# A change to a kernel

A Trainium2 kernel in raw Bass. Each change is traced through the code before it is run; then its result is given, and at the end why.

## The inputs

From the reference program:

~~~python
D_MODEL = 1024
BATCH = 1
SEQ = 256
DEPTH = 2
HEAD_DIM = 64
GROUP_HEADS = 4
GROUP_WIDTH = GROUP_HEADS * HEAD_DIM
N_GROUPS = 4
MIX_WIDTH = N_GROUPS * GROUP_WIDTH
ROPE_THETA = 10000.0
EPS = 1e-6
Q_BLOCK = 128
NEG = -1e30
MLA_Q_RANK = 192
MLA_KV_RANK = 128
MLA_NOPE = 64
MLA_ROPE = 32
MLA_V = 64
MLA_QK = MLA_NOPE + MLA_ROPE
SWA_KV_HEADS = 2
WINDOW = 128
MOBA_BLOCK = 256
MOBA_TOPK = 3
D_FF = 2816
CONV_WIDTH = 3
PLE_DIM = 256
SB_COLS = 3 * GROUP_WIDTH
MLA_COLS = MLA_Q_RANK + MLA_KV_RANK + MLA_ROPE
SWA_COLS = GROUP_WIDTH + 2 * SWA_KV_HEADS * HEAD_DIM
MOBA_COLS = 3 * GROUP_WIDTH
OFF_SB = 0
OFF_MLA = OFF_SB + SB_COLS
OFF_SWA = OFF_MLA + MLA_COLS
OFF_MOBA = OFF_SWA + SWA_COLS
N_IN = OFF_MOBA + MOBA_COLS
kernel_name = 'hybrid_parallel_head_groups_block'
_drawn_inputs = setup_inputs
def setup_inputs(seed: int = 0) -> dict:
    key = jax.random.key(seed)
    ks = jax.random.split(key, 32)
    f32 = jnp.float32
    def nrm(k, shape, fan_in):
        return jax.random.normal(k, shape, f32) * (fan_in ** -0.5)
    def gain(k, shape):
        return 1.0 + 0.05 * jax.random.normal(k, shape, f32)
    L = DEPTH
    return {
        'x': jax.random.normal(ks[0], (BATCH, SEQ, D_MODEL), f32),
        'p': jax.random.normal(ks[1], (DEPTH, BATCH, SEQ, PLE_DIM), f32),
        'positions': jnp.tile(jnp.arange(SEQ, dtype=jnp.int32)[None, :], (BATCH, 1)),
        'attn_norm': gain(ks[2], (L, D_MODEL)),
        'w_in': nrm(ks[3], (L, D_MODEL, N_IN), D_MODEL),
        'mla_q_norm': gain(ks[4], (L, MLA_Q_RANK)),
        'mla_w_uq': nrm(ks[5], (L, MLA_Q_RANK, GROUP_HEADS * MLA_QK), MLA_Q_RANK),
        'mla_kv_norm': gain(ks[6], (L, MLA_KV_RANK)),
        'mla_w_ukv': nrm(ks[7], (L, MLA_KV_RANK, GROUP_HEADS * (MLA_NOPE + MLA_V)), MLA_KV_RANK),
        'mla_q_gain': gain(ks[8], (L, MLA_QK)),
        'mla_k_gain': gain(ks[9], (L, MLA_QK)),
        'swa_q_gain': gain(ks[10], (L, HEAD_DIM)),
        'swa_k_gain': gain(ks[11], (L, HEAD_DIM)),
        'swa_sinks': 0.5 * jax.random.normal(ks[12], (L, GROUP_HEADS), f32),
        'moba_q_gain': gain(ks[13], (L, HEAD_DIM)),
        'moba_k_gain': gain(ks[14], (L, HEAD_DIM)),
        'group_norm': gain(ks[15], (L, MIX_WIDTH)),
        'w_o': nrm(ks[16], (L, MIX_WIDTH, D_MODEL), MIX_WIDTH * 2 * DEPTH),
        'ffn_norm': gain(ks[17], (L, D_MODEL)),
        'w_up': nrm(ks[18], (L, D_MODEL, 2 * D_FF), D_MODEL),
        'conv_w': nrm(ks[19], (L, CONV_WIDTH, 2 * D_FF), CONV_WIDTH),
        'conv_b': 0.01 * jax.random.normal(ks[20], (L, 2 * D_FF), f32),
        'w_down': nrm(ks[21], (L, D_FF, D_MODEL), D_FF * 2 * DEPTH),
        'ple_proj': nrm(ks[22], (L, PLE_DIM, D_MODEL), PLE_DIM * 2 * DEPTH),
        'ple_gate': nrm(ks[23], (L, D_MODEL, D_MODEL), D_MODEL),
    }
def setup_inputs(seed=0):
    import zlib
    import numpy as np
    out = dict(_drawn_inputs(seed))
    spreads = {}
    factors = {'mla_q_norm': 4.667,
     'mla_q_gain': 4.278,
     'mla_k_gain': 4.526,
     'swa_q_gain': 4.066,
     'swa_k_gain': 4.485,
     'swa_sinks': 64.0,
     'moba_q_gain': 4.8,
     'moba_k_gain': 4.567,
     'conv_b': 8.0}
    for name, (base, spread) in spreads.items():
        noise = np.random.default_rng([zlib.crc32(name.encode()), seed]).standard_normal(out[name].shape)
        drawn = base * np.exp(spread * noise) if base else spread * noise
        out[name] = __import__('jax').numpy.asarray(drawn.astype(out[name].dtype))
    for name, factor in factors.items():
        out[name] = (out[name] * factor).astype(out[name].dtype)
    return out
~~~

## The kernel

This version passes the check below. Parts that the changes do not touch are left out, as marked.

~~~python
from contextlib import ExitStack
import numpy as np
import concourse.bass as bass
from concourse import mybir
F32 = mybir.dt.float32
F32R = mybir.dt.float32r
BF16 = mybir.dt.bfloat16
I32 = mybir.dt.int32
ALU = mybir.AluOpType
ACT = mybir.ActivationFunctionType
AX = mybir.AxisListType
P = 128
D = 1024
SEQ = 256
DEPTH = 2
TT = SEQ // P
KT = D // P
# ... lines 18 to 23 left out
QR, KVR = 192, 128
NOPE, PE_DIM = 64, 32
QK = NOPE + PE_DIM
DFF = 2816
FT = DFF // P
PLE = 256
# ... lines 30 to 55 left out
STEPS = FT // 2
# ... lines 57 to 87 left out
NB = _cols(8)
# ... lines 89 to 93 left out
GROUP_ORDER = [SB, MLA, MOBA, SWA]
PER_LAYER = {
# ... lines 96 to 109 stand in the diff
}
PAIRED = (0, 2, 1, 3)
GROUPED = (0, 1, 2, 3)
EVEN_ODD = ((slice(0, HD), slice(0, H, 2)), (slice(HD, P), slice(1, H, 2)))
# ... lines 114 to 117 left out
AT_START, AT_MIDDLE, AT_GATE = (4, 5, 6, 7), (4, 6, 5, 7), (4, 5, 6, 7)
PROJ_BANKS = (4, 6, 5, 7)
def part_heads(order, part):
    if part == 1:
# ... lines 122 to 129 stand in the diff
        def sem(name):
            return ctx.enter_context(nc.semaphore(name))
# ... lines 132 to 137 left out
        hT = sb("hT", [P, KT, SEQ])
# ... lines 139 to 142 left out
        pT = sb("pT", [P, 2, SEQ])
        ng = sb("ng", [P, 2 * D])
        gcol = sb("gcol", [P, DEPTH, KT])
        rrow = sb("rrow", [P, SEQ])
# ... lines 147 to 153 stand in the diff
        causal = sb("causal", [P, P], BF16)
# ... lines 155 to 168 left out
        pr = sb("pr", [P, 2, TT, 512])
# ... lines 170 to 181 left out
        with nc.sbuf_tensor("pt_r", [P, 1536], F32R) as pt_r:
# ... lines 183 to 189 stand in the diff
            "p (t h n) -> p t h n", t=TT, h=H)
# ... lines 191 to 203 left out
        raw_landed = [sem(f"raw_landed{n}") for n in range(DEEP)]
        h_made = sem("h_made")
        l_made = sem("l_made")
        ffn_l_made = sem("ffn_l_made")
        w_used = sem("w_used")
# ... lines 209 to 214 stand in the diff
        rope_step, rope_arg, rope_sin = sem("rope_step"), sem("rope_arg"), sem("rope_sin")
        rope_done = sem("rope_done")
# ... lines 217 to 230 stand in the diff
            t, half = divmod(i, 2)
            return t, slice(half * 512, (half + 1) * 512)
# ... lines 233 to 236 left out
        def unit_done(eng, layer, u, turn=0):
            eng.wait_ge(w_used, turn * 6 + (layer * UNITS + u + 1 + RING))
# ... lines 239 to 243 left out
        def ffn_lows(layer, u):
# ... lines 245 to 252 stand in the diff
                    slot, k = u % DEEP, src.shape[1]
                    if layer or u >= DEEP:
                        sp.wait_ge(w_used, turn * 6 + (layer * UNITS + u - DEEP + 1 + RING))
# ... lines 256 to 259 left out
                def load_up(s, half, u, turn=0):
                    w = w_up[layer].rearrange("(k p) n -> p k n", p=P)
                    load(w[:, :, bass.ds(s * 256 + half * DFF, 256)], u, turn)
                def load_down(s, u, turn=0):
# ... lines 264 to 272 stand in the diff
                for s in range(LOOP_FROM):
                    for half in range(2):
                        load_up(s, half, unit_gate(s) + half)
# ... lines 276 to 282 stand in the diff
                        for half in range(2):
# ... lines 284 to 289 left out
            for i in range(4):
                t, c = quarter(i)
                sp.wait_ge(F["x_done"], 4 * (DEPTH - 1) + i + 1)
                sp.dma_start(out[0, t * P:(t + 1) * P, c], x[:, t, c]).then_inc(out_landed, 16)
            sp.wait_ge(out_landed, 16 * 4)
        @block.gpsimd
        def _(pool):
# ... lines 297 to 322 left out
            for layer in range(DEPTH):
                base = before(layer)
                def low(u, turn=0):
                    slot, n = u % DEEP, COLS[u]
                    pool.wait_ge(h_made, turn * 6 + highs(layer, u))
                    pool.tensor_tensor(wl[:, slot, 0:n], raw[:, slot, 0:n],
                                       wh[:, u % RING, 0:n].bitcast(F32), ALU.subtract
                                       ).then_inc(ffn_l_made, 1)
                def x_root(n, t):
                    pool.wait_ge(F["x_squared"], base["x_squared"] + 4 * n + 2 * t + 2)
                    chained(pool.tensor_tensor(stat(ST_X + 4 + t), stat(ST_X + 2 * t),
                                               stat(ST_X + 2 * t + 1), ALU.add))
                    chained(mean(ST_X + 4 + t, 1, D))
                    pool.tensor_tensor(stat(ST_X + 6 + t), stat(ST_X + 4 + t), neg_half[:, 0:1],
                                       ALU.pow).then_inc(F["roots"], 1)
                def group_root(n):
                    pool.wait_ge(F["group_sq"], base["group_sq"] + TT * (n + 1))
                    chained(mean(ST_G + 4 * n, TT, GW))
                    inverse_root(ST_G + 4 * n, TT).then_inc(F["roots"], 1)
                def query_scale(rs, r, width):
                    pool.tensor_scalar(stat(rs, 8).rearrange("p (t h) -> p t h", t=TT), r,
                                       width ** -0.5, 0.0, ALU.mult, ALU.add
                                       ).then_inc(F["roots"], 1)
                def heads_root(a, kh, rs, n):
                    m = TT * (H + kh)
                    pool.wait_ge(F["sums_ready"], base["sums_ready"] + n)
                    chained(mean(a, m, HD))
# ... lines 350 to 364 stand in the diff
                            return sg[:, a:a + n].unsqueeze(1).broadcast_to([P, TT, n])
# ... lines 366 to 374 left out
                inverse_root(ST_L, 4).then_inc(F["roots"], 1)
# ... lines 376 to 404 left out
        def _(act):
            act.dma_start(pos_i[:], positions.rearrange("a (t p) -> p (a t)", p=P),
                          allow_slow_non_contiguous=True).then_inc(pos_landed, 16)
            act.dma_start(gcol[:], attn_cols).then_inc(gcol_landed, 16)
            def x_square(i):
# ... lines 410 to 418 stand in the diff
                    slot, n = u % DEEP, COLS[u]
                    act.wait_ge(raw_landed[slot],
                                (turn * (6 // DEEP) + (layer * (UNITS // DEEP) + u // DEEP + 1)) * 16)
                    last = u - RING
                    while last in WHOLE:
                        last -= RING
                    act.wait_ge(w_used, turn * 6 + (layer * UNITS + last + 1 + RING))
                    act.activation(wh[:, u % RING, 0:n], raw[:, slot, 0:n], ACT.Copy
                                   ).then_inc(h_made, 1)
                def x_high(n, banks, quarters=range(4)):
# ... lines 429 to 434 stand in the diff
                        else:
                            act.wait_ge(F["xT_ready"], base["xT_ready"] + n + k + 1)
                            src = ps[:, banks[k], :].rearrange("p (k n) -> p k n", k=4)
                        act.activation(hT_h[:, c[0], c[1]], src, ACT.Copy
                                       ).then_inc(F["xT_high"], 1)
                def copied(dst, src, ready, n, done, **kw):
                    if ready == "unit":
                        unit_done(act, layer, n)
                    else:
                        act.wait_ge(F[ready], base[ready] + n)
                    act.activation(dst, src, ACT.Copy, **kw).then_inc(F[done], 1)
# ... lines 446 to 452 left out
                def exps(g, rs, den, order=PAIRED, parts=range(PARTS)):
# ... lines 454 to 457 left out
                    for part in parts:
                        act.wait_ge(F["softmax_bias"], base["softmax_bias"] + PARTS * g + part + 1)
# ... lines 460 to 462 left out
                        for i, col in enumerate(cols):
                            c = PART_COLS[part].start + i * w
                            act.activation(pb[:, c:c + w],
                                           ps[:, PART_BANKS[part], i * w:(i + 1) * w], ACT.Exp,
                                           bias=stat(NB + col), scale=stat(rs + col),
# ... lines 468 to 483 left out
                if layer:
                    act.wait_ge(F["x_done"], 4 * layer)
                    x_square(3).then_inc(F["x_squared"], 1)
# ... lines 487 to 492 left out
                if layer == 0:
                    act.wait_ge(consts_made, 12)
# ... lines 495 to 502 stand in the diff
                           "pr_ready")
                for t in range(TT):
# ... lines 505 to 512 stand in the diff
                           ps[:, 4 + t, 0:384].rearrange("p (k n) -> p k n", k=3),
# ... lines 514 to 517 left out
                for t in range(TT):
                    copied(mq[:, t].rearrange("p h n -> p (h n)"), ps[:, 4 + 2 * t, 0:H * QK],
                           "mla_up", 1 + t, "mla_up_ready")
                    copied(pr[:, 0, t, :], ps[:, 5 + 2 * t, :], "lat_T", 2, "mla_up_ready")
                act.wait_ge(F["mla_up_ready"], base["mla_up_ready"] + 4)
# ... lines 523 to 529 stand in the diff
                        mkv[:, t, :, 0:NOPE], ACT.Square).then_inc(F["squared"], 1)
                for t in range(TT):
                    rooted(v_sb[:, t, :], ps[:, t, 0:256], t, "unit", M_SB_V, "v_ready")
# ... lines 533 to 550 left out
                act.wait_ge(F["pr_ready"], base["pr_ready"] + 4)
                act.wait_ge(F["sums_ready"], base["sums_ready"] + 2)
                act.activation(rot[:], pr[:, 1], ACT.Square).then_inc(F["squared"], 1)
# ... lines 554 to 631 left out
                def mlp(s, par, this, u, turn=0):
# ... lines 633 to 635 left out
                    if not (isinstance(s, int) and s < 2):
                        act.wait_ge(F["g_low"], base["g_low"] + s - 1)
                    for half in range(2):
                        unit_done(act, layer, this + half, turn)
                        for j in range(2):
                            f = bass.ds(s * 2 + (half * FT + j), 1)
                            act.activation(cv[par][:, 2 * half + j, :],
                                           ps[:, bank + half, j * 256:(j + 1) * 256],
                                           ACT.Identity, bias=conv[:, 3, f],
                                           scale=conv[:, 2, f]).then_inc(F["tap2"], 1)
# ... lines 646 to 649 left out
                    act.activation(cv[par][:, 0:2, :], cv[par][:, 0:2, :], ACT.Silu
                                   ).then_inc(F["silu"], 1)
                    act.wait_ge(F["prod"], base["prod"] + s + 1)
                    if not (isinstance(s, int) and s < 2):
                        unit_done(act, layer, this + 2, turn)
                    act.activation(gT_h[:, par], cv[par][:, 0:2, :], ACT.Copy
# ... lines 656 to 662 stand in the diff
                    for j in range(2):
# ... lines 664 to 669 left out
                for b in range(4):
# ... lines 671 to 677 left out
                    if layer + 1 < DEPTH and b:
                        act.wait_ge(F["x_done"], base["x_done"] + b)
                        x_square(b - 1).then_inc(F["x_squared"], 1)
        @block.tensor
        def _(pe):
            pe.sem_inc(w_used, RING)
            pe.wait_ge(consts_made, 12)
            for layer in range(DEPTH):
# ... lines 686 to 695 left out
                def split_product(dst, a_h, a_l, b_h, b_l, start, stop):
                    pe.matmul(dst, a_h, b_h, start=start, stop=False, skip_group_check=True)
# ... lines 698 to 707 stand in the diff
                        if u in WHOLE:
                            mm = pe.matmul(o, hT[:, k, tok], raw[:, slot, c], start=k == 0,
                                           stop=k == KT - 1, skip_group_check=True)
                        else:
                            mm = split_product(o, hT_h[:, k, tok], hT_l[:, k, tok],
                                               wh[:, high, c], wl[:, slot, c], k == 0,
                                               k == KT - 1)
                    if t == TT - 1 and i == n - 1:
                        mm.then_inc(w_used, 1)
                def project(u, banks, col):
                    for t in range(TT):
                        project_tile(u, t, banks, col)
                def project_T(u, bank):
                    slot, high = unit(u)
                    for j in range(2):
                        for k in range(KT):
                            c = slice(k * 256 + j * P, k * 256 + (j + 1) * P)
                            mm = split_product(ps[:, bank, j * 256:(j + 1) * 256],
                                               wh[:, high, c], wl[:, slot, c], hT_h[:, k, :],
                                               hT_l[:, k, :], k == 0, k == KT - 1)
                    mm.then_inc(w_used, 1)
                def x_T(src, banks, ready, free=None, quarters=range(4)):
                    for k in quarters:
                        t, half = divmod(k, 2)
                        if free and half == 0:
# ... lines 733 to 742 stand in the diff
                                              src[:, t, c:c + P], ident[:])
                        mm.then_inc(F["xT_ready"], 1)
# ... lines 745 to 790 left out
                def pv(g, v, bank, order=PAIRED):
                    for part in range(PARTS):
                        pe.wait_ge(F["pt_ready"], base["pt_ready"] + PARTS * g + part + 1)
# ... lines 794 to 799 left out
                        for i, h in enumerate(order[part:part + 2]):
                            for k in range(TT):
                                c = PART_COLS[part].start + i * 256 + k * P
                                mm = pe.matmul(ps[:, bank, 256 + h * HD:256 + (h + 1) * HD],
                                               pt[:, c:c + P], v(h, k), start=(k == 0),
# ... lines 805 to 854 stand in the diff
                    pe.matmul(o, cT[:, 0, tok], uq[:, 0, :], start=True, stop=False)
# ... lines 856 to 863 stand in the diff
                for b in range(2):
# ... lines 865 to 880 left out
                def mla_T(t):
# ... lines 882 to 885 left out
                    mm.then_inc(F["mla_T"], 1)
                pe.wait_ge(F["v_ready"], base["v_ready"] + 2)
                pe.wait_ge(F["mla_qk"], base["mla_qk"] + 2)
# ... lines 889 to 1013 left out
                def project_p(n):
                    slot, _ = unit(U_PROJ)
                    t, half = divmod(n, 2)
                    for k in range(2):
                        c = slice(k * D + half * 512, k * D + half * 512 + 512)
                        mm = pe.matmul(ps[:, PROJ_BANKS[n], :], pT[:, k, t * P:(t + 1) * P],
                                       raw[:, slot, c], start=k == 0, stop=k == 1)
                    if n < 3:
# ... lines 1022 to 1027 stand in the diff
                pe.wait_ge(F["mix_ready"], base["mix_ready"] + 4)
                project_out(4)
# ... lines 1030 to 1123 left out
        def _(dve):
            tt, stt, ts = dve.tensor_tensor, dve.scalar_tensor_tensor, dve.tensor_scalar
# ... lines 1126 to 1135 left out
            def rope_angles():
                dve.wait_ge(pos_landed, 16)
                rope_chained(dve.tensor_copy(pos_f[:], pos_i[:]))
                dve.wait_ge(consts_made, 7)
                angle, turns = tmp[:, 128:192], tmp[:, 192:256]
                for t in range(TT):
                    rope_chained(ts(angle[:, t * 32:(t + 1) * 32], inv_freq[:], pos_f[:, t:t + 1],
                                    None, ALU.mult))
                rope_chained(ts(turns, angle, float(1.0 / (2.0 * np.pi)), MAGIC, ALU.mult,
                                ALU.add))
                rope_chained(ts(turns, turns, -MAGIC, None, ALU.add))
                for part in TWO_PI:
                    rope_chained(stt(angle, turns, -part, angle, ALU.mult, ALU.add))
                pi = 3.1415925
                rope_chained(ts(tmp[:, 0:64], angle, pi, -pi, ALU.min, ALU.max))
                rope_chained(ts(tmp[:, 64:128], tmp[:, 0:64], -1.0, None, ALU.mult))
                rope_chained(tt(tmp[:, 64:128], tmp[:, 64:128], tmp[:, 0:64], ALU.min))
                ts(tmp[:, 64:128], tmp[:, 64:128], float(np.pi / 2), None, ALU.add
                   ).then_inc(rope_arg, 1)
            def rope_tables():
                dve.wait_ge(rope_sin, 2)
                dve.tensor_copy(rope_c[:, :, 32:64], rope_c[:, :, 0:32])
                chained(ts(rope_s[:, :, 0:32], rope_s[:, :, 32:64], -1.0, None, ALU.mult))
                for a in range(2):
                    dve.tensor_copy(rope_c32[:, :, a * 16:(a + 1) * 16], rope_c[:, :, 0:32:2])
                    last = dve.tensor_copy(rope_s32[:, :, a * 16:(a + 1) * 16],
                                           rope_s[:, :, a * 32:(a + 1) * 32:2])
                last.then_inc(rope_done, 1)
                dve.wait_ge(rope_done, 1)
            def turned(layer, k):
                base = before(layer)
                t, half = divmod(k, 2)
                dve.wait_ge(F["xT_ready"], base["xT_ready"] + k + 1)
                c = slice(4 * half, 4 * half + 4)
                tt(hT[:, c, t * P:(t + 1) * P],
                   ps[:, AT_START[k], :].rearrange("p (k n) -> p k n", k=4),
                   gcol[:, layer, c].unsqueeze(2).broadcast_to([P, 4, P]), ALU.mult
                   ).then_inc(F["hT_ready"], 1)
            for layer in range(DEPTH):
                base = before(layer)
                def norm(n):
                    for i in range(4):
                        t, c = quarter(i)
                        dve.wait_ge(F["roots"], base["roots"] + 10 * n + t + 1)
                        g = ng[:, G_FFN + c.start:G_FFN + c.stop]
                        stt(hn[:, t, c], x[:, t, c], stat(ST_X + 6 + t), g, ALU.mult, ALU.mult
                            ).then_inc(F["hn_ready"], 1)
                def x_low(n, banks, quarters=range(4)):
# ... lines 1184 to 1189 stand in the diff
                        tt(hT_l[o], src, hT_h[o].bitcast(F32), ALU.subtract
# ... lines 1191 to 1203 left out
                def rotated(kh, name):
                    if kh == H:
                        tt(rot[:], rot[:], tmp2, ALU.add).then_inc(F[name], 1)
# ... lines 1207 to 1215 left out
                def low(u):
                    slot, n = u % DEEP, COLS[u]
                    dve.wait_ge(h_made, highs(layer, u))
                    tt(wl[:, slot, 0:n], raw[:, slot, 0:n], wh[:, u % RING, 0:n].bitcast(F32),
                       ALU.subtract).then_inc(l_made, 1)
# ... lines 1221 to 1240 left out
                def row_max(g, rs, order=PAIRED, sinks=None):
                    if g:
                        dve.wait_ge(F["probs_ready"], base["probs_ready"] + 8 * g)
                    for part in range(PARTS):
                        heads = part_heads(order, part)
                        def col(a):
# ... lines 1247 to 1263 left out
                def probs_out(g):
                    group_low(g)
                    dve.wait_ge(F["pv_ready"], base["pv_ready"] + g + 1)
                    for part in range(PARTS):
                        dve.wait_ge(F["probs_T"], base["probs_T"] + PARTS * g + part + 1)
# ... lines 1269 to 1275 left out
                def divided(n, bank, den, pv_n):
                    dve.wait_ge(F["pv_ready"], base["pv_ready"] + pv_n)
                    chained(dve.reciprocal(stat(RDEN, 8), stat(den, 8)))
                    tt(out_heads(n), ps[:, bank, :].rearrange("p (t h n) -> p t h n", t=TT, h=H),
                       stat(RDEN, 8).rearrange("p (t h) -> p t h", t=TT).unsqueeze(3)
                       .broadcast_to([P, TT, H, HD]), ALU.mult).then_inc(F["group_out"], 1)
                def group_norm(n):
                    dve.wait_ge(F["roots"], base["roots"] + 7 + n)
                    c = GROUP_ORDER[n] * GW
                    for t in range(TT):
                        last = stt(hn[:, t, c:c + GW], hn[:, t, c:c + GW],
                                   stat(ST_G + 4 * n + 2 + t),
                                   ng[:, G_GROUP + c:G_GROUP + c + GW], ALU.mult, ALU.mult)
# ... lines 1289 to 1309 stand in the diff
                    last = dve.tensor_reduce(stat(a, 2), rot[:, :, c:c + w], AX.X, ALU.add)
# ... lines 1311 to 1326 left out
                chained(tt(kp, pr[:, 0, :, QR + KVR:MLA_COLS],
                           sg[:, S_MLAK + NOPE:S_MLAK + QK].unsqueeze(1)
# ... lines 1329 to 1335 stand in the diff
                        v = pr[:, 0, t, c:c + w]
# ... lines 1337 to 1356 stand in the diff
                unit_done(dve, layer, M_SB_K)
                sb_rooted(slice(0, P), slice(H, H + 2), 3, 1.0)
                low(5)
# ... lines 1360 to 1370 left out
                rope32(qpe, qpe, [tmp[:, 512 + 256 * a:768 + 256 * a].rearrange(
                    "p (t h n) -> p t h n", t=TT, h=H) for a in range(2)], [P, TT, H]
                    ).then_inc(F["mla_qk"], 1)
                dve.wait_ge(F["roots"], base["roots"] + 4)
# ... lines 1375 to 1439 left out
                def add_to_x(name, unit, done):
                    for b in range(4):
# ... lines 1442 to 1446 left out
                        tt(x[:, t, c], x[:, t, c], ps[:, b, :], ALU.add).then_inc(F[done], 1)
# ... lines 1448 to 1451 left out
                def mlp(s, par):
                    bank = 4 + 2 * par
                    for tap, name, before in ((1, "tap1", "tap2"), (0, "conv_done", "tap1")):
                        d = 2 - tap
                        for i in range(4):
# ... lines 1457 to 1460 left out
                            stt(o, ps[:, bank + half, j * 256:j * 256 + SEQ - d],
                                conv[:, tap, f], o, ALU.mult, ALU.add).then_inc(F[name], 1)
                    dve.wait_ge(F["silu"], base["silu"] + s + 1)
                    dve.wait_ge(F["conv_done"], base["conv_done"] + s * 4 + 4)
                    g = cv[par][:, 0:2, :]
                    tt(g, g, cv[par][:, 2:4, :], ALU.mult).then_inc(F["prod"], 1)
# ... lines 1467 to 1472 stand in the diff
                    for j in range(2):
# ... lines 1474 to 1476 left out
                for b in range(4):
# ... lines 1478 to 1482 left out
                    tt(x[:, t, c], x[:, t, c], hn[:, t, c], ALU.add).then_inc(F["x_done"], 1)
# ... lines 1484 to 1486 left out
def kernel(x, p, positions, attn_norm, w_in, mla_q_norm, mla_w_uq, mla_kv_norm, mla_w_ukv,
# ... lines 1488 to 1491 left out
    a = {k: np.asarray(v) for k, v in locals().items() if k not in ("bacc", "run_bass_kernel_spmd")}
    norm_gains = np.concatenate([a["attn_norm"], a["ffn_norm"], a["group_norm"]], axis=1)
    attn_cols = a["attn_norm"].reshape(DEPTH, KT, P).transpose(2, 0, 1)
# ... lines 1495 to 1506 stand in the diff
                   dynamic_dma_scratch_size=1024)
    args = [nc.dram_tensor(k, v.shape, mybir.dt.from_np(v.dtype), kind="ExternalInput").ap()
            for k, v in arrays.items()]
# ... lines 1510 to 1513 left out
~~~

## The check

Each version is built for the chip and then run in the instruction-level simulator with its race detector on. The run must end, and the outputs must be finite and agree with the reference within bounds. A version can fail by a data race, a semaphore race, a deadlock, NaN or inf, wrong values, a read of memory that it has not written, or a refusal by the build. The simulator fills memory that was never written with NaN and refuses most reads of bytes that still belong to an earlier tile.

## Change 1, to the kernel above

~~~diff
--- before.py
+++ after.py
@@ -96,14 +96,14 @@
     "x_squared": 8, "roots": 12, "hn_ready": 4, "xT_ready": 12, "hT_ready": 4, "diag_made": 1, "row_root": 1,
     "xT_high": 12, "xT_low": 12, "pr_ready": 8, "squared": 7, "sums_ready": 4, "ssk_ready": 1,
     "lat_done": 2, "lat_T": 2, "cT_ready": 2, "mla_up": 2, "mla_up_ready": 4, "v_ready": 6,
-    "mla_qk": 2, "mla_T": 2, "mT_ready": 4, "conv_T": 1, "conv_ready": 1, "moba_qk": 1,
+    "mla_qk": 2, "mla_T": 2, "mT_ready": 4, "rrow_ready": 1, "moba_qk": 1,
     "moba_T": 2, "mobaT_ready": 6, "swa_qk": 1, "swa_T": 2, "swaT_ready": 6, "sbT_ready": 3,
     "scores_ready": 9, "softmax_bias": 9, "sink_arg": 3,
     "sink_exp": 1, "probs_ready": 24, "probs_T": 9, "pt_ready": 9, "pv_ready": 4,
     "group_out": 4, "group_sq": 8, "group_done": 4, "sb_z": 3, "sb_abs": 3, "sb_exp": 3,
     "sb_log": 3, "sb_soft": 3, "sp_high": 3, "sp_low": 3, "sb_minus": 3, "sb_probs": 3, "groups_T": 4, "mix_ready": 4, "mix_low": 4,
     "wo_done": 3, "x_mid": 4, "tap2": 4 * STEPS, "tap1": 4 * STEPS, "conv_done": 4 * STEPS,
-    "silu": STEPS, "prod": STEPS, "g_high": STEPS, "g_low": STEPS, "p_T": 1, "pT_ready": 1,
+    "silu": STEPS, "prod": STEPS, "g_high": STEPS, "g_low": STEPS,
     "proj_done": 3, "pp_ready": 4, "down_done": 3, "x_mlp": 4, "gate_ready": 3, "sigmoid": 4, "ple_term": 4,
     "x_done": 4, "tables": 1, "sg_landed": 16, "uq_landed": 16, "uq2_landed": 16,
     "ukv_landed": 16, "conv_landed": 16, "p_landed": 16, "ng_landed": 16,
@@ -122,8 +122,8 @@
         return slice(0, H)
     heads = order[part:part + 2]
     return slice(H + heads[0], H + heads[1] + 1, heads[1] - heads[0])
-def build(nc, x_in, p_in, positions, w_in, w_uq, w_ukv, attn_cols, norm_gains, small_gains, w_o, w_up,
-          conv_rows, w_down, ple_proj, ple_gate, out):
+def build(nc, x_in, x_cols, p_cols, positions, w_in, w_uq, w_ukv, attn_cols, norm_gains,
+          small_gains, w_o, w_up, conv_cols, w_down, ple_proj, ple_gate, out):
     with ExitStack() as ctx:
         def sb(name, shape, dt=F32):
             return ctx.enter_context(nc.sbuf_tensor(name, shape, dt))
@@ -147,7 +147,6 @@
         sg = sb("sg", [P, S_ALL])
         uq = sb("uq", [P, 2, H * QK])
         ukv = sb("ukv", [P, H * 2 * HD])
-        p_sb = sb("p_sb", [P, TT, PLE])
         conv = sb("conv", [P, 4, 2 * FT])
         ident = sb("ident", [P, P])
         ident_b = sb("ident_b", [P, P], BF16)
@@ -183,7 +182,6 @@
             pass
         pt = sb("pt", [P, 1536])
         st = sb("st", [P, ST_ALL])
-        conv_raw = sb("conv_raw", [2 * FT, 4, P])
         neg_half = sb("neg_half", [P, 16])
         ps = ctx.enter_context(nc.psum_tensor("ps", [P, 8, 512], F32))
         mk = hT[:].rearrange("p k n -> p (k n)")[:, 0:TT * H * QK].rearrange(
@@ -209,6 +207,7 @@
         x_landed = [sem(f"x_landed{t}") for t in range(TT)]
         pos_landed = sem("pos_landed")
         gcol_landed = sem("gcol_landed")
+        xT_landed = [sem(f"xT_landed{half}") for half in range(2)]
         out_landed = sem("out_landed")
         consts_made = sem("consts_made")
         signs_made = sem("signs_made")
@@ -217,14 +216,14 @@
         dve_step, pool_step = sem("dve_step"), sem("pool_step")
         F = {name: sem(name) for name in PER_LAYER}
         block = ctx.enter_context(nc.Block())
-        def load_small(eng, layer):
+        def load_gains(eng, layer):
             eng.dma_start(sg[:], small_gains[layer].partition_broadcast(P)
                           ).then_inc(F["sg_landed"], 16)
+        def load_latent(eng, layer):
             eng.dma_start(uq[:, 0, :], w_uq[layer][0:P, :]).then_inc(F["uq_landed"], 16)
             eng.dma_start(uq[0:QR - P, 1, :], w_uq[layer][P:QR, :]
                           ).then_inc(F["uq2_landed"], 16)
             eng.dma_start(ukv[:], w_ukv[layer]).then_inc(F["ukv_landed"], 16)
-            eng.dma_start(conv_raw[:], conv_rows[layer]).then_inc(F["conv_landed"], 16)
         def before(layer):
             return {name: layer * count for name, count in PER_LAYER.items()}
         def quarter(i):
@@ -245,8 +244,6 @@
             return layer * (UNITS - U_POOL) + (u + 1 - U_POOL)
         @block.sync
         def _(sp):
-            for t in range(TT):
-                sp.dma_start(x[:, t, :], x_in[0, t * P:(t + 1) * P, :]).then_inc(x_landed[t], 16)
             for layer in range(DEPTH):
                 base = before(layer)
                 def load(src, u, turn=0):
@@ -264,9 +261,18 @@
                     load(w_down[layer][bass.ds(s * 256, 256), :].rearrange(
                         "(k p) n -> p k n", p=P), u, turn)
                 for u, (c, w, k, n) in enumerate(WIN_PARTS):
+                    if layer == 0 and u in (M_MLA_A, M_MLA_B):
+                        sp.dma_start(hT[:, k:k + n, :], x_cols[:, k:k + n, :]
+                                     ).then_inc(xT_landed[u], 16)
                     load(rows(w_in, k, n)[:, :, c:c + w], u)
                     if layer == 0 and u == M_SB_Q:
-                        load_small(sp, 0)
+                        for t in range(TT):
+                            sp.dma_start(x[:, t, :], x_in[0, t * P:(t + 1) * P, :]
+                                         ).then_inc(x_landed[t], 16)
+                    if layer == 0 and u == M_SB_K:
+                        load_gains(sp, 0)
+                    if layer == 0 and u == M_SB_V:
+                        load_latent(sp, 0)
                 for n, (k, m) in enumerate(WO_ROWS):
                     load(rows(w_o, k, m), U_WO + n)
                 load(rows(ple_proj, 0, 2), U_PROJ)
@@ -276,7 +282,8 @@
                     if s > 1:
                         load_down(s - 2, unit_gate(s) + 2)
                 if layer + 1 < DEPTH:
-                    load_small(sp, layer + 1)
+                    load_gains(sp, layer + 1)
+                    load_latent(sp, layer + 1)
                 with sp.Fori(0, LOOPS) as turn:
                     for j in range(2):
                         u = unit_gate(LOOP_FROM + j)
@@ -350,15 +357,14 @@
                     chained(inverse_root(a, m))
                     r = stat(a + m, m).rearrange("p (t h) -> p t h", t=TT)
                     query_scale(rs, r[:, :, 0:H], HD)
-                for t in range(TT):
-                    x_root(0, t)
                 if layer == 0:
-                    pool.wait_ge(F["roots"], 2)
                     pool.memset(uq[QR - P:P, 1, :], 0.0).then_inc(consts_made, 1)
                     pool.wait_ge(consts_made, 13)
                     for z in (qk_sb, qk_moba, qk_swa):
                         pool.memset(z[:, 0:H, :], 0.0).then_inc(consts_made, 1)
                     pool.wait_ge(consts_made, 16)
+                for t in range(TT):
+                    x_root(0, t)
                 def make_tables():
                     for i, c in enumerate((S_SWAQ, S_SWAK, S_MOBAQ, S_MOBAK)):
                         def gain(a, n):
@@ -410,9 +416,6 @@
                 t, c = quarter(i)
                 return act.activation(hn[:, t, c], x[:, t, c], ACT.Square,
                                       accum_out=stat(ST_X + i))
-            for i in range(4):
-                act.wait_ge(x_landed[i // 2], 16)
-                x_square(i).then_inc(F["x_squared"], 1)
             for layer in range(DEPTH):
                 base = before(layer)
                 def high(u, turn=0):
@@ -429,6 +432,8 @@
                     for k in quarters:
                         t, half = divmod(k, 2)
                         c = slice(4 * half, 4 * half + 4), slice(t * P, (t + 1) * P)
+                        if n == 0 and layer == 0:
+                            c = slice(2 * k, 2 * k + 2), slice(0, SEQ)
                         if n == 0:
                             act.wait_ge(F["hT_ready"], base["hT_ready"] + k + 1)
                             src = hT[:, c[0], c[1]]
@@ -495,8 +500,13 @@
                     for o, t in ((neg_tri_r, neg_tri), (neg_ones_r, neg_ones)):
                         act.activation(o[:], t[:], ACT.Copy).then_inc(signs_made, 1)
                 high(2)
-                act.dma_start(p_sb[:], p_in[layer, 0].rearrange("(t p) n -> p t n", p=P)
-                              ).then_inc(F["p_landed"], 16)
+                if layer == 0:
+                    for i in range(4):
+                        act.wait_ge(x_landed[i // 2], 16)
+                        x_square(i).then_inc(F["x_squared"], 1)
+                act.dma_start(pT[:], p_cols[layer]).then_inc(F["p_landed"], 16)
+                act.dma_start(conv[:], conv_cols[layer]).then_inc(F["conv_landed"], 16)
+                high(3)
                 act.wait_ge(F["roots"], base["roots"] + 2)
                 for t in range(TT):
                     rooted(pr[:, 0, t, 0:MLA_COLS], ps[:, t, 0:MLA_COLS], t, "unit", M_MLA_B,
@@ -505,8 +515,6 @@
                     act.wait_ge(F["pr_ready"], base["pr_ready"] + t + 1)
                     act.activation(rot[:, t, 0:MLA_COLS], pr[:, 0, t, 0:MLA_COLS], ACT.Square
                                    ).then_inc(F["squared"], 1)
-                high(3)
-                copied(pT[:], ps[:, 6, :].rearrange("p (k n) -> p k n", k=2), "p_T", 1, "pT_ready")
                 high(4)
                 for t in range(TT):
                     copied(cT[:, :, t * P:(t + 1) * P],
@@ -523,7 +531,6 @@
                 act.wait_ge(F["sums_ready"], base["sums_ready"] + 1)
                 act.activation(rot[:, :, 0:H * QK], mq.rearrange("p t h n -> p t (h n)"),
                                ACT.Square).then_inc(F["squared"], 1)
-                act.wait_ge(F["conv_T"], base["conv_T"] + 1)
                 for t in range(TT):
                     act.activation(
                         tmp[:, t * 256:(t + 1) * 256].rearrange("p (h n) -> p h n", h=H),
@@ -656,7 +663,7 @@
                                    ).then_inc(F["g_high"], 1)
                     if not (isinstance(s, int) and s < 1) and not down_early:
                         high(u + 2, turn)
-                act.wait_ge(F["conv_ready"], base["conv_ready"] + 1)
+                act.wait_ge(F["conv_landed"], base["conv_landed"] + 16)
                 for s in range(LOOP_FROM):
                     mlp(s, s % 2, unit_gate(s), unit_gate(s + 1))
                 with act.Fori(0, LOOPS) as turn:
@@ -698,10 +705,10 @@
                     pe.matmul(dst, a_h, b_l, start=False, stop=False, skip_group_check=True)
                     return pe.matmul(dst, a_l, b_h, start=False, stop=stop,
                                      skip_group_check=True)
-                def project_tile(u, t, banks, col, quarters=None, part=None):
+                def project_tile(u, t, banks, col, after=None, part=None):
                     (slot, high), (_, w, k0, n) = unit(u), WIN_PARTS[u]
-                    if quarters is not None:
-                        pe.wait_ge(F["hT_ready"], base["hT_ready"] + 2 * t + quarters + 1)
+                    if after:
+                        pe.wait_ge(F["hT_ready"], base["hT_ready"] + after)
                     for i in part or range(n):
                         k, c, tok = k0 + i, slice(i * w, (i + 1) * w), slice(t * P, (t + 1) * P)
                         o = ps[:, banks[t], col:col + w]
@@ -733,10 +740,8 @@
                             pe.wait_ge(F[free], base[free] + 2 * t + 2)
                         if ready:
                             pe.wait_ge(F[ready[0]], base[ready[0]] + ready[1] + k + 1)
-                        elif layer:
+                        else:
                             pe.wait_ge(F["x_done"], 4 * (layer - 1) + k + 1)
-                        else:
-                            pe.wait_ge(x_landed[t], 16)
                         for j in range(4):
                             c = (4 * half + j) * P
                             mm = pe.transpose(ps[:, banks[k], j * P:(j + 1) * P],
@@ -805,50 +810,43 @@
                                                stop=(k == TT - 1), skip_group_check=True)
                     mm.then_inc(F["pv_ready"], 1)
                 if layer == 0:
-                    x_T(x, AT_START, None)
-                    project_tile(M_MLA_A, 0, (0, 1), 0, quarters=0)
-                    project_tile(M_MLA_A, 1, (0, 1), 0, quarters=0)
-                    project_tile(M_MLA_B, 0, (0, 1), 0, quarters=1)
+                    pe.sem_inc(F["xT_ready"], 4)
+                    project_tile(M_MLA_A, 0, (0, 1), 0, after=1, part=(0, 1))
+                    project_tile(M_MLA_A, 0, (0, 1), 0, after=2, part=(2, 3))
+                    project_tile(M_MLA_A, 1, (0, 1), 0)
+                    project_tile(M_MLA_B, 0, (0, 1), 0, after=3, part=(0, 1))
+                    project_tile(M_MLA_B, 0, (0, 1), 0, after=4, part=(2, 3))
+                    project_tile(M_MLA_B, 1, (0, 1), 0)
                 else:
                     x_T(x, AT_START, None, quarters=(0, 1))
-                    project_tile(M_MLA_A, 0, (0, 1), 0, quarters=0)
+                    project_tile(M_MLA_A, 0, (0, 1), 0, after=1)
                     x_T(x, AT_START, None, quarters=(2,))
-                    project_tile(M_MLA_B, 0, (0, 1), 0, quarters=1, part=(0, 1))
+                    project_tile(M_MLA_B, 0, (0, 1), 0, after=2, part=(0, 1))
                     x_T(x, AT_START, None, quarters=(3,))
                     project_tile(M_MLA_B, 0, (0, 1), 0, part=(2, 3))
-                    project_tile(M_MLA_A, 1, (0, 1), 0, quarters=0)
-                project_tile(M_MLA_B, 1, (0, 1), 0, quarters=1)
-                pe.wait_ge(F["conv_landed"], base["conv_landed"] + 16)
+                    project_tile(M_MLA_A, 1, (0, 1), 0, after=3)
+                    project_tile(M_MLA_B, 1, (0, 1), 0, after=4)
                 pe.wait_ge(F["xT_low"], base["xT_low"] + 4)
                 project_T(M_SB_Q, 2)
-                for a in range(4):
-                    mm = pe.transpose(ps[:, 7, a * 44:a * 44 + 44], conv_raw[:, a, :],
-                                      ident[0:2 * FT, 0:2 * FT])
-                mm.then_inc(F["conv_T"], 1)
                 pe.wait_ge(F["diag_made"], base["diag_made"] + 1)
                 pe.matmul(ps[:, 7, 256:512], neg_ones[:], tmp[:, 768:1024], start=True,
                           stop=True, skip_group_check=True).then_inc(F["row_root"], 1)
-                pe.wait_ge(F["p_landed"], base["p_landed"] + 16)
-                for k in range(2):
-                    for t in range(TT):
-                        mm = pe.transpose(ps[:, 6, k * 256 + t * P:k * 256 + (t + 1) * P],
-                                          p_sb[:, t, k * P:(k + 1) * P], ident[:])
-                mm.then_inc(F["p_T"], 1)
+                project_T(M_SB_K, 3)
                 for t in range(TT):
                     pe.wait_ge(F["lat_done"], base["lat_done"] + t + 1)
                     for n, (c, w) in enumerate(((0, P), (P, QR - P), (QR, KVR))):
                         mm = pe.transpose(ps[0:w, 4 + t, n * P:(n + 1) * P], pr[:, 0, t, c:c + w],
                                           ident[:])
                     mm.then_inc(F["lat_T"], 1)
-                project_T(M_SB_K, 3)
+                pe.wait_ge(F["pr_ready"], base["pr_ready"] + 2)
+                project(M_SB_V, (0, 1), 0)
                 if layer == 0:
                     pe.wait_ge(consts_made, 16)
                 pe.wait_ge(F["uq_landed"], base["uq_landed"] + 16)
                 pe.wait_ge(F["uq2_landed"], base["uq2_landed"] + 16)
                 pe.wait_ge(F["ukv_landed"], base["ukv_landed"] + 16)
                 pe.wait_ge(F["cT_ready"], base["cT_ready"] + 2)
-                pe.wait_ge(F["conv_ready"], base["conv_ready"] + 1)
-                pe.wait_ge(F["pT_ready"], base["pT_ready"] + 1)
+                pe.wait_ge(F["rrow_ready"], base["rrow_ready"] + 1)
                 for t in range(TT):
                     tok = slice(t * P, (t + 1) * P)
                     o = ps[:, 4 + 2 * t, 0:H * QK]
@@ -856,8 +854,6 @@
                     pe.matmul(o, cT[:, 1, tok], uq[:, 1, :], start=False, stop=True)
                     pe.matmul(ps[:, 5 + 2 * t, :], cT[:, 2, tok], ukv[:], start=True, stop=True
                               ).then_inc(F["mla_up"], 1)
-                pe.wait_ge(F["pr_ready"], base["pr_ready"] + 2)
-                project(M_SB_V, (0, 1), 0)
                 pe.wait_ge(F["sbT_ready"], base["sbT_ready"] + 3)
                 project(M_MOBA_Q, (2, 3), 0)
                 pe.wait_ge(F["mla_up_ready"], base["mla_up_ready"] + 4)
@@ -1022,6 +1018,7 @@
                         mm.then_inc(F["proj_done"], 1)
                     else:
                         mm.then_inc(w_used, 1)
+                pe.wait_ge(F["p_landed"], base["p_landed"] + 16)
                 project_p(0)
                 group_T(3)
                 project_p(1)
@@ -1184,6 +1181,8 @@
                     for k in quarters:
                         t, half = divmod(k, 2)
                         o = (slice(None), slice(4 * half, 4 * half + 4), slice(t * P, (t + 1) * P))
+                        if n == 0 and layer == 0:
+                            o = (slice(None), slice(2 * k, 2 * k + 2), slice(0, SEQ))
                         dve.wait_ge(F["xT_high"], base["xT_high"] + n + k + 1)
                         src = hT[o] if n == 0 else ps[:, banks[k], :].rearrange(
                             "p (k n) -> p k n", k=4)
@@ -1289,21 +1288,27 @@
                     last.then_inc(F["group_done"], 1)
                 if layer == 0:
                     dve.wait_ge(gcol_landed, 16)
-                    for k in range(4):
-                        turned(layer, k)
-                    rope_angles()
+                    for i in range(4):
+                        if i % 2 == 0:
+                            dve.wait_ge(xT_landed[i // 2], 16)
+                        o = hT[:, 2 * i:2 * i + 2, :]
+                        tt(o, o, gcol[:, 0, 2 * i:2 * i + 2].unsqueeze(2).broadcast_to(
+                            [P, 2, SEQ]), ALU.mult).then_inc(F["hT_ready"], 1)
+                        if i == 1:
+                            rope_angles()
                 else:
                     for k in range(2, 4):
                         turned(layer, k)
                 x_low(0, AT_START)
                 low(2)
+                if layer == 0:
+                    rope_tables()
                 dve.wait_ge(F["roots"], base["roots"] + 2)
                 for t in range(TT):
                     last = ts(tmp[:, 768 + t * P:768 + (t + 1) * P], ident[:],
                               stat(ST_X + 6 + t), -1.0, ALU.mult, ALU.mult)
                 last.then_inc(F["diag_made"], 1)
-                if layer == 0:
-                    rope_tables()
+                low(3)
                 dve.wait_ge(F["sg_landed"], base["sg_landed"] + 16)
                 dve.wait_ge(F["squared"], base["squared"] + 2)
                 for a, c, w in ((ST_L, 0, QR), (ST_L + 2, QR, KVR), (ST_PE, QR + KVR, PE_DIM)):
@@ -1329,7 +1334,7 @@
                            .broadcast_to([P, TT, PE_DIM]), ALU.mult))
                 chained(rope32(kpe[:], kp, [tmp[:, 576 + 64 * a:640 + 64 * a].rearrange(
                     "p (t n) -> p t n", t=TT) for a in range(2)], [P, TT]))
-                low(3)
+                low(4)
                 dve.wait_ge(F["roots"], base["roots"] + 3)
                 for t in range(TT):
                     for j, (c, w, g) in enumerate(((0, QR, S_QN), (QR, KVR, S_KVN))):
@@ -1337,20 +1342,16 @@
                         last = stt(v, v, stat(ST_L + 4 + 2 * j + t), sg[:, g:g + w], ALU.mult,
                                    ALU.mult)
                     last.then_inc(F["lat_done"], 1)
-                dve.wait_ge(F["conv_T"], base["conv_T"] + 1)
                 dve.wait_ge(F["row_root"], base["row_root"] + 1)
-                dve.tensor_copy(rrow[:], ps[:, 7, 256:512])
-                dve.tensor_copy(conv[:], ps[:, 7, 0:176].rearrange("p (a n) -> p a n", a=4)
-                                ).then_inc(F["conv_ready"], 1)
+                dve.tensor_copy(rrow[:], ps[:, 7, 256:512]).then_inc(F["rrow_ready"], 1)
                 def sb_rooted(rows, heads, bank, scale):
                     c = ps[rows, bank, :].rearrange("p (k n) -> p k n", k=2)
                     stt(qk_sb[rows, heads, :], c, scale,
                         rrow[rows].unsqueeze(1).broadcast_to([rows.stop - rows.start, 2, SEQ]),
                         ALU.mult, ALU.mult).then_inc(F["sbT_ready"], 1)
-                low(4)
                 if layer == 0:
                     dve.wait_ge(consts_made, 16)
-                dve.wait_ge(F["conv_ready"], base["conv_ready"] + 1)
+                dve.wait_ge(F["rrow_ready"], base["rrow_ready"] + 1)
                 unit_done(dve, layer, M_SB_Q)
                 for rows, heads in EVEN_ODD:
                     sb_rooted(rows, heads, 2, HD ** -0.5)
@@ -1467,6 +1468,7 @@
                     dve.wait_ge(F["g_high"], base["g_high"] + s + 1)
                     tt(gT_l[:, par], g, gT_h[:, par].bitcast(F32), ALU.subtract
                        ).then_inc(F["g_low"], 1)
+                dve.wait_ge(F["conv_landed"], base["conv_landed"] + 16)
                 for s in range(LOOP_FROM):
                     mlp(s, s % 2)
                 with dve.Fori(0, LOOPS) as turn:
@@ -1495,12 +1497,14 @@
     small = np.concatenate([a[n] for n in (
         "swa_q_gain", "swa_k_gain", "moba_q_gain", "moba_k_gain", "mla_q_gain", "mla_k_gain",
         "mla_q_norm", "mla_kv_norm", "swa_sinks")], axis=1)
-    taps = a["conv_w"].reshape(DEPTH, 3, 2 * FT, P).transpose(0, 2, 1, 3)
-    bias = a["conv_b"].reshape(DEPTH, 2 * FT, 1, P)
-    conv_rows = np.concatenate([taps, bias], axis=2)
-    arrays = {"x_in": a["x"], "p_in": a["p"], "positions": a["positions"], "w_in": a["w_in"],
+    taps = a["conv_w"].reshape(DEPTH, 3, 2 * FT, P).transpose(0, 3, 1, 2)
+    bias = a["conv_b"].reshape(DEPTH, 1, 2 * FT, P).transpose(0, 3, 1, 2)
+    conv_cols = np.concatenate([taps, bias], axis=2)
+    x_cols = a["x"][0].T.reshape(KT, P, SEQ).transpose(1, 0, 2)
+    p_cols = a["p"][:, 0].transpose(0, 2, 1).reshape(DEPTH, PLE // P, P, SEQ).transpose(0, 2, 1, 3)
+    arrays = {"x_in": a["x"], "x_cols": x_cols, "p_cols": p_cols, "positions": a["positions"], "w_in": a["w_in"],
               "w_uq": a["mla_w_uq"], "w_ukv": a["mla_w_ukv"], "attn_cols": attn_cols, "norm_gains": norm_gains,
-              "small_gains": small, "w_o": a["w_o"], "w_up": a["w_up"], "conv_rows": conv_rows,
+              "small_gains": small, "w_o": a["w_o"], "w_up": a["w_up"], "conv_cols": conv_cols,
               "w_down": a["w_down"], "ple_proj": a["ple_proj"], "ple_gate": a["ple_gate"]}
     arrays = {k: np.ascontiguousarray(v) for k, v in arrays.items()}
     nc = bacc.Bacc("TRN2", target_bir_lowering=False, num_devices=1,
~~~

### Trace

1. The hunks in order.
- `PER_LAYER`: drops `conv_T`, `conv_ready`, `p_T`, `pT_ready`; adds `rrow_ready`.
- Signature: `x_cols`, `p_cols`, `conv_cols`. Buffers `p_sb` and `conv_raw` go; the list `xT_landed` (2) is added.
- `load_small` splits into `load_gains` and `load_latent`. SP now loads `hT` from `x_cols` at units 0 and 1, `x` after unit M_SB_Q, gains after M_SB_K, latent weights after M_SB_V.
- Pool: `x_root` moves behind the memsets; the wait on `roots` 2 goes.
- ACT: `x_square` moves behind `high(2)`; DMAs fill `pT` and `conv`; `high(3)` moves up; layer 0 slices become `2k:2k+2` by 256 tokens; the `conv_T` wait goes and the `conv_ready` wait becomes `conv_landed`.
- PE: `after` replaces `quarters`; at its start layer 0 has no transposes of `x`, only `sem_inc(xT_ready, 4)` in their place. SB_K and SB_V move up; the conv and p transposes go.
- DVE: scales `hT` in place; moves `rope_angles`, `rope_tables`, `low(3)`, `low(4)`; uses `rrow_ready`; waits on `conv_landed`.
- Host: layouts and argument dict.

2. Host layouts. `x[0].T` is [1024,256], reshaped to [8,128,256] and transposed to [128,8,256], which is `hT`'s [P,KT,SEQ]. `p_cols` goes [2,256,256] to [2,2,128,256] to [2,128,2,256]; one layer is `pT`. The taps become [2,128,3,44] and the bias [2,128,1,44]; joined on axis 2 they give [2,128,4,44], matching `conv`, with bias at index 3 as `conv[:, 3, f]` reads. The dict order equals the signature order.

3. Loading `hT`. `xT_landed[u]` has two entries, so the units must be 0 and 1. The constants are not printed, but `start=k == 0` with A first, and `project_T(M_SB_Q` paired with `high(2)`, agree. Chunks are k 0..3 and 4..7. DVE waits `xT_landed[0]` at i=0 and `[1]` at i=2, each for 16, one DMA per semaphore. It then scales 2i:2i+2, giving `hT_ready` 1..4. Both operands are SBUF fp32, which VectorE may take, and `gcol_landed` is waited first.

4. PE readers in layer 0. A t0: `after=1` for k 0,1 and `after=2` for k 2,3. A t1 needs nothing more. B t0: `after=3` for k 4,5 and `after=4` for 6,7. B t1 is covered. `start` fires at k=0 in bank 0 and bank 1 once each, `stop` at k=7. `w_used` rises on A t1 and B t1, in unit order. In layer 1 the old 2t+quarters+1 gives 1, 2, 3, 4 at the same calls.

5. The split slices. ACT waits `hT_ready` k+1 and copies `2k:2k+2` over all tokens; DVE's `x_low` waits `xT_high` k+1 and takes the same slice. Over k=0..3 all eight rows are covered. The n != 0 calls keep the old form.

6. Does `xT_ready` still count right? PE alone raises it: +4 by `sem_inc`, then the transposes. Layer 0 reads it only for n >= 4, above those four, and `turned` runs only for layer 1, with that layer's base. The total stays 12.

7. Could SP and the others lock? `x` loads after unit 2, whose slot wait, if any, is on unit 0 (or an earlier turn); unit 0 needs only `hT`. ACT reaches `x_square` after `high(2)`; x_high before it needs `hT_ready` 4, which DVE gives without waiting on ACT. `rope_sin` must be made before `high(2)`, since every ACT line from there to the `cT` copies is printed and none is a sine; so `rope_tables` after `low(2)` can proceed. Pool then gives roots 1 and 2, DVE makes the diagonal, and PE does row_root after SB_Q.

8. The next stretch. DVE `low(3)` needs ACT `high(3)`, now ahead of ACT's roots wait. PE's SB_K needs `low(3)`. ACT's `high(4)` may need unit 2 finished and its load may need unit 1 or 2; SB_Q depends on neither gains nor latent weights. DVE `low(4)` precedes `lat_done`; ACT `high(4)` precedes the `cT` copies and waits for none of them. PE's SB_V then finds `low(4)` done, and `load_latent` follows the load of unit 4. Completion order of units remains 2, 3, 4, 5, so the `w_used` thresholds hold. No cycle.

9. PSUM. SB_K takes bank 3; in layer 1 its old readers finished before the fourth `x_done`, which `x_T` waits for. SB_V overwrites banks 0 and 1 after `pr_ready` 2, meaning ACT has read both. Latent transposes use banks 4 and 5; in layer 1 `after=4` proves `turned` has read them. Bank 7 is written by row_root and copied by DVE; mla_up waits `rrow_ready` before its t=1 output there. Bank 6 has no pending reader. MOBA_Q into 2, 3 still waits `sbT_ready` 3.

10. Removed waits. ACT's `conv_T` wait preceded a write of `tmp[:, 0:512]`. ACT still waits `mla_up_ready` 4, which follows mla_up, `rrow_ready` and `lat_done`; row_root reads only `tmp` 768:1024. DVE still waits `row_root` before `rope32` reuses those columns. DVE's `rrow` read-after-write, which the Trainium skill's VectorE page says needs a semaphore despite the DRAIN, is closed by `dve.wait_ge(F["rrow_ready"], ...)`.

11. `x` was formerly ordered for DVE through PE too. ACT waits both `x_landed`, squares, Pool makes `roots`, and DVE waits `roots` + 2 before any later write of `x`. The squares also scribble on `hn` ahead of its first group output.

12. Does layer 1's DMA into `pT` or `conv` overtake layer 0 readers? ACT passes `act.wait_ge(F["x_done"], 4 * layer)` before issuing. `x_done` follows DVE's own conv reads and, through the projection terms, PE's `pT` reads. Consumers wait the full increment: PE `p_landed` before `project_p(0)`, ACT and DVE `conv_landed`, each base + 16. The Trainium skill's DMA page says only the full 16 means landed; each semaphore has one DMA per layer, the second issued after those waits.

13. Pool. Without the `roots` wait the memsets run earlier. `uq[64:128, 1]` is disjoint from the DMA's `uq[0:64, 1]`. `x_root` now follows `consts_made` 16, a stronger guard for `neg_half`. Where the first 12 increments come from, and whether a constant or `qk_*` shares space with anything, is left out; the old gate depended on squares, not on constants.

14. `rope_angles` lost PE's indirect `consts_made` 12 and keeps 7 for `inv_freq`. Whether Pool's constants 8 to 12 use `tmp` is not printed. Its result passes to ACT by `rope_arg`.

15. Semaphores change by +3 and -4, and SBUF only shrinks. The riskiest new access is the DMA into `hT`, scaled in place and read by PE; `dve.wait_ge(xT_landed[i // 2], 16)` with `hT_ready` closes it. Next is the refill of `conv`, closed by the `x_done` wait. No printed line yields a fault; the forecast is a pass, with the unseen constant setup as the remaining doubt.

Verdict before the run: it passes the check (chance of passing: 84 in 100).

### Result

The version read memory that it had not written, or went out of bounds.

~~~text
RuntimeError: Attempt to read data for psum tensor ps (id: 1) accessed memory that's partially uninitialized
~~~

## Trying a fix

The message names the PSUM tensor `ps` but gives no bank or instruction. The printed read that fits is ACT's layer 0 copy into `cT` from `ps[:, 4 + t, 0:384]`, all 128 partitions. The latent transposes write `ps[0:w, 4 + t, ...]`; their second has `w` = `QR - P` = 64, so partitions 64 to 127 of columns 128 to 255 stay unwritten. Formerly `x_T(x, AT_START, None)` had filled banks 4 to 7; the change deleted that call. A repair must put finite values there, because `cT[:, 1, tok]` is multiplied with `uq[:, 1, :]`, whose rows 64 to 127 are zero. Transposing 128 columns from column 128 does so with normalised latents, already covered by `lat_done`. Narrowing the copy alone would leave `cT` rows unwritten.

~~~diff
--- before.py
+++ after.py
@@ -835,5 +835,5 @@
                 for t in range(TT):
                     pe.wait_ge(F["lat_done"], base["lat_done"] + t + 1)
-                    for n, (c, w) in enumerate(((0, P), (P, QR - P), (QR, KVR))):
+                    for n, (c, w) in enumerate(((0, P), (P, P), (QR, KVR))):
                         mm = pe.transpose(ps[0:w, 4 + t, n * P:(n + 1) * P], pr[:, 0, t, c:c + w],
                                           ident[:])
~~~

The three transposes now write every partition of columns 0 to 383 in banks 4 and 5, exactly what the copy reads. The added source columns 192 to 255 of `pr` are already read by the third transpose after the same wait, and their products meet zero rows of `uq`. No count or space changes. The remaining risk is a left-out read of banks 4 to 7, such as columns 384 to 511 of banks 4 and 6, that also relied on the deleted transposes. Chance of passing: 85 in 100.

The patched version passed the check.

The run confirms that the wider second transpose cures the fault; the patched version was not run on a chip. It keeps the whole change and adds no wait. "A repair must put finite values there" is too strong: copying 64 rows of that block and multiplying `cT[0:QR - P, 1, tok]` with `uq[0:QR - P, 1, :]` would also mend it, at the copy and in the product.

## Why change 1 failed

The rule comes from the check: PSUM must be written before it is read, even where the value read is later multiplied by zero. Before the change, the 128-partition transposes of `x` wrote the same bytes earlier in layer 0, so the narrow latent transpose left old but initialised numbers behind it, and the zeroed rows of `uq` cancelled them.

On a chip, not run: the Trainium skill's PSUM page says a fresh process reads 0.0 and later kernels inherit old data. Zeros or finite leftovers are harmless. By arithmetic, a NaN or infinity left there would pass the zero weight, so harm depends on the previous kernel.

The trace in hindsight. Step 9 went wrong. It says "Latent transposes use banks 4 and 5" and then asks only whether earlier readers had finished. It never compared the region written with the region read, although `ps[0:w, ...]` and `ps[:, 4 + t, 0:384]` are both printed.

Step 1 noted "layer 0 has no transposes", and step 6 followed only the semaphore count of the removed `x_T`. Neither listed the bytes which that call had written.

Step 13 saw that the zeroed `uq[64:128, 1]` is disjoint from the DMA, but did not ask which half-filled operand needs those zeros. Step 15 ranked the `hT` load as the riskiest access and overlooked this read. Its "No printed line yields a fault" was false.

Step 7's "slot wait, if any, is on unit 0" rests on `DEEP`, whose value is not printed.

To carry over. When a change removes writes to PSUM or SBUF, compare the partitions and columns that the remaining earlier writers cover with those that every later read takes, even where zero weights cancel the excess.
